# A change to a kernel

A Trainium2 kernel in Tile for eight cores. Each change is traced through the code before it is run; then its result is given, and at the end why.

## The inputs

From the reference program:

~~~python
D_MODEL = 1024
BATCH = 1
SEQ = 1024
DEPTH = 1
CONV_CH = D_MODEL
CONV_K = 31
HEAD_DIM = 128
N_HEADS = D_MODEL // HEAD_DIM
DELTA_W = N_HEADS * HEAD_DIM
SHORT_CONV = 5
N_DIR = 2
CHUNK = 64
D_FF = -(-8 * D_MODEL // (3 * 256)) * 256
PLE_DIM = 256
NORM_EPS = 1e-6
LN_EPS = 1e-5
IN_SIZES = (CONV_CH, CONV_CH, DELTA_W, DELTA_W, DELTA_W, DELTA_W,
            N_DIR * N_HEADS, N_DIR * N_HEADS, D_MODEL, D_MODEL)
IN_TOTAL = sum(IN_SIZES)
kernel_name = "hybrid_conformer_gdn_parallel_block"
_drawn_inputs = setup_float32
def setup_float32(seed: int = 0) -> dict:
    key = jax.random.key(0)
    ks = jax.random.split(key, 32)
    f32 = jnp.float32
    def nrm(k, shape, fan_in):
        return jax.random.normal(k, shape, f32) * (fan_in ** -0.5)
    def gain(k, shape):
        return 1.0 + 0.05 * jax.random.normal(k, shape, f32)
    def small(k, shape):
        return 0.01 * jax.random.normal(k, shape, f32)
    a_log = jnp.log(jax.random.uniform(ks[10], (DEPTH, N_DIR, N_HEADS), f32, 1.0, 16.0))
    dt = jnp.exp(jax.random.uniform(ks[11], (DEPTH, N_DIR, N_HEADS), f32,
                                    float(np.log(1e-3)), float(np.log(1e-1))))
    dt_bias = dt + jnp.log(-jnp.expm1(-dt))
    return {
        "x": jax.random.normal(ks[0], (BATCH, SEQ, D_MODEL), f32),
        "p": jax.random.normal(ks[1], (DEPTH, BATCH, SEQ, PLE_DIM), f32),
        "g_mix": gain(ks[2], (DEPTH, D_MODEL)),
        "w_in": nrm(ks[3], (DEPTH, D_MODEL, IN_TOTAL), D_MODEL),
        "conv_dw_w": nrm(ks[4], (DEPTH, CONV_K, CONV_CH), CONV_K),
        "conv_dw_b": small(ks[5], (DEPTH, CONV_CH)),
        "conv_ln_g": gain(ks[6], (DEPTH, CONV_CH)),
        "conv_ln_b": small(ks[7], (DEPTH, CONV_CH)),
        "w_conv_out": nrm(ks[8], (DEPTH, CONV_CH, D_MODEL), CONV_CH),
        "qkv_conv_w": nrm(ks[9], (DEPTH, SHORT_CONV, 3 * DELTA_W), SHORT_CONV),
        "a_log": a_log,
        "dt_bias": dt_bias,
        "delta_norm_g": gain(ks[12], (DEPTH, HEAD_DIM)),
        "w_delta_out": nrm(ks[13], (DEPTH, DELTA_W, D_MODEL), DELTA_W),
        "w_o": nrm(ks[14], (DEPTH, D_MODEL, D_MODEL), D_MODEL),
        "g_ffn": gain(ks[15], (DEPTH, D_MODEL)),
        "w_gate_up": nrm(ks[16], (DEPTH, D_MODEL, 2 * D_FF), D_MODEL),
        "w_down": nrm(ks[17], (DEPTH, D_FF, D_MODEL), D_FF),
        "g_pl": gain(ks[18], (DEPTH, D_MODEL)),
        "w_pl_gate": nrm(ks[19], (DEPTH, D_MODEL, D_MODEL), D_MODEL),
        "w_pl_proj": nrm(ks[20], (DEPTH, PLE_DIM, D_MODEL), PLE_DIM),
        "g_pl_proj": gain(ks[21], (DEPTH, D_MODEL)),
        "g_final": gain(ks[22], (D_MODEL,)),
    }
def setup_float32(seed=0):
    import zlib
    import numpy as np
    out = dict(_drawn_inputs(seed))
    spreads = {}
    factors = {'conv_dw_b': 8.0,
     'conv_ln_g': 2.96,
     'conv_ln_b': 28.544,
     'delta_norm_g': 4.071,
     'g_pl': 25.42,
     'g_pl_proj': 9.307,
     'g_ffn': 2.696}
    for name, (base, spread) in spreads.items():
        noise = np.random.default_rng([zlib.crc32(name.encode()), seed]).standard_normal(out[name].shape)
        drawn = base * np.exp(spread * noise) if base else spread * noise
        out[name] = __import__('jax').numpy.asarray(drawn.astype(out[name].dtype))
    for name, factor in factors.items():
        out[name] = (out[name] * factor).astype(out[name].dtype)
    return out
def setup_inputs():
    return {k: jnp.asarray(v).astype(jnp.bfloat16) for k, v in setup_float32(0).items()}
~~~

## The kernel

This version passes the check below. Parts that the changes do not touch are left out, as marked.

~~~python
import random
from contextlib import ExitStack
from concourse import mybir, bass
from concourse.libnrt import PhysicalAddress, get_dma_mask_from_physical, logical_to_physical_core_id
from concourse.masks import make_identity
BF = mybir.dt.bfloat16
F32 = mybir.dt.float32
I32 = mybir.dt.int32
A = mybir.AluOpType
ACTF = mybir.ActivationFunctionType
R = ("core_a", "core_b", "hbm")
def input_shard_spec():
    return {
        "conv_dw_w": (None, None, R),
        "conv_dw_b": (None, R),
        "a_log": (None, None, R),
        "dt_bias": (None, None, R),
        "p": (None, None, R, None),
    }
KB = 1024
LIVES = {}
def _life(names, size, a, b):
    for n in names.split():
        LIVES[n] = (size, a, b)
# ... lines 25 to 79 left out
_life("gfin", 2 * KB, 0, 12)
_life("xr2", 4 * KB, 9, 12)
_life("sqs", 4 * KB, 9, 11)
_life("identf rdg", 512, 9, 9)
_life("rB", 512, 10, 10)
_life("h2", 2 * KB, 9, 10)
_life("hb", 2 * KB, 9, 11)
_life("h3", 2 * KB, 11, 12)
_life("hh", 22 * 256, 10, 11)
_life("sg", 3 * KB, 10, 10)
# ... lines 90 to 158 left out
WEND = [8] * 4 + [9] * 2 + [10] * 11 + [11] * 6 + [12] * 2
WSTART = []
BUDGET = 192 * KB
LIMIT = 372 * KB // 2
def _starts():
    use = [sum(v[0] for v in LIVES.values() if v[1] <= p <= v[2]) for p in range(14)]
    lo = 2
    for i in range(25):
        while lo < WEND[i] and any(use[p] + 8 * KB > LIMIT for p in range(lo, WEND[i] + 1)):
            lo += 1
        WSTART.append(lo)
        for p in range(lo, WEND[i] + 1):
            use[p] += 8 * KB
        LIVES[f"w{i}"] = (8 * KB, lo, WEND[i])
_starts()
def _place():
    rnd = random.Random(1)
    for attempt in range(400):
        key = {n: (v[0] * (1 + v[2] - v[1])) * (1.0 if attempt == 0 else rnd.uniform(0.3, 1.7)) for n, v in LIVES.items()}
        done, off, top = [], {}, 0
        for n in sorted(LIVES, key=lambda n: (-key[n], n)):
            sz, a, b = LIVES[n]
            sz = -(-sz // 64) * 64
            busy = sorted((o, o + s) for o, s, a2, b2 in done if not (b2 < a or b < a2))
            o = 0
            for lo, hi in busy:
# ... lines 185 to 190 left out
        if top <= BUDGET:
            return off
    raise AssertionError("tiles do not fit")
class ActSets:
    def __init__(self, tc):
        self.tc, self.nc = tc, tc.nc
        self.prev_load = None
        self.cur = []
    def _dep(self, later, earlier):
        self.tc.add_manual_dep(
            later.ins, earlier.ins.name,
            mybir.DependencyInfo(mybir.DependencyClass.NoSync, mybir.DependencyReason.DATA),
            reason="activation table order")
    def switch(self, name):
        ld = self.nc.scalar.preload_act_table_set(name)
        for i in self.cur:
            self._dep(ld, i)
        if self.prev_load is not None and not self.cur:
            self._dep(ld, self.prev_load)
        self.prev_load = ld
        self.cur = []
    def __call__(self, out, in_, func, **kw):
        i = self.nc.scalar.activation(out=out, in_=in_, func=func, **kw)
        if self.prev_load is not None:
            self._dep(i, self.prev_load)
        self.cur.append(i)
        return i
def kernel(tc, ins, outs):
# ... lines 219 to 222 left out
    LNEXP, SILU = "natural_log_exp_and_others", "silu_and_others"
# ... lines 224 to 227 left out
    with es:
        const = es.enter_context(tc.sbuf_pool(name="const", bufs=1))
        ps = es.enter_context(tc.psum_pool(name="ps", bufs=6))
        big = es.enter_context(tc.sbuf_pool(name="big", bufs=1))
        offs = _place()
        def T(name, shape, dt, bufs=1):
            if name in offs:
                return big.tile(shape, dt, name=name, tag=name, bufs=bufs, offset=offs[name])
            return const.tile(shape, dt, name=name, tag=name, bufs=bufs)
        def bank(dt=F32, tag="g", shape=None):
            return ps.tile(shape or [128, 512], dt, tag=tag, bufs={"g": 5, "f": 2, "s": 1}[tag], name=tag)
# ... lines 239 to 244 left out
        def seg(off, name):
            t = T(name, [128, 8, 128], BF)
            sp.dma_start(out=t[:], in_=wi[:, bass.ds(pid * 128 + off, 128)].rearrange("(k p) c -> p k c", p=128))
            return t
# ... lines 249 to 274 left out
        H = [slice(0, 512), slice(512, 1024)]
        W = {}
        def behind(first, later):
            tc.add_manual_dep(later.ins, first.ins.name, mybir.DependencyInfo(mybir.DependencyClass.NoSync, mybir.DependencyReason.DATA), reason="issue order")
        def gate(i, dep):
            if dep is not None:
                tc.add_manual_dep(i.ins, dep.ins.name, mybir.DependencyInfo(mybir.DependencyClass.Sync, mybir.DependencyReason.DATA), reason="load behind an exchange")
        gates = {}
        prev_w = []
        def wload(out, in_, dep):
            i = sp.dma_start(out=out, in_=in_)
            if dep is not None:
                gate(i, dep)
            if prev_w:
                behind(prev_w[-1], i)
            prev_w.append(i)
        def stage(n, dep=None):
            dep = gates.get("late") if n > 8 else dep
            first8 = [i for i in range(25) if WSTART[i] == 8][:1]
            for i in range(25):
                if WSTART[i] != n:
                    continue
                t = T(f"w{i}", [128, 4096], BF)
                if n == 8:
                    dep = xc2_i if i in first8 else gate_mm
                if i < 6 or i >= 23:
                    name = ["w_conv_out", "w_delta_out", "w_o"][i // 2] if i < 6 else "w_pl_gate"
                    hf = i % 2 if i < 6 else i - 23
                    v = t[:].rearrange("p (k n) -> p k n", k=8)
                    wload(v, ins[name][0][:, hf * 512:(hf + 1) * 512].rearrange("(k p) n -> p k n", p=128), dep)
                elif i < 17:
                    c = i - 6
                    v = t[:].rearrange("p (k g n) -> p k g n", k=8, g=2)
                    for g in range(2):
                        wload(v[:, :, g, :], ins["w_gate_up"][0][:, g * 2816 + c * 256: g * 2816 + (c + 1) * 256].rearrange("(k p) n -> p k n", p=128), dep)
                else:
                    c = i - 17
                    m = 4 if c < 5 else 2
                    v = t[:].rearrange("p (k n) -> p k n", k=4)
                    wload(v[:, 0:m, :], ins["w_down"][0][c * 512:c * 512 + m * 128, :].rearrange("(k p) n -> p k n", p=128), dep)
                W[i] = v
        identb = const.tile([128, 128], BF, name="identb")
        make_identity(nc, identb[:])
        identf = const.tile([128, 128], F32, name="identf")
        pool_e.tensor_copy(out=identf[:], in_=identb[:])
        ident2 = const.tile([128, 128], BF, name="ident2")
        pool_e.tensor_scalar(out=ident2[:], in0=identb[:], scalar1=2.0, scalar2=None, op0=A.mult)
        onesb = const.tile([128, 128], BF, name="onesb")
        dve.memset(onesb[:], 1.0)
        onesd = const.tile([128, 128], BF, name="onesd")
        dve.memset(onesd[:], 1.0 / 1024.0)
        onesf = const.tile([128, 128], F32, name="onesf")
        dve.memset(onesf[:], 1.0)
        cst = const.tile([128, 4], F32, name="cst")
# ... lines 329 to 332 left out
        def rpow(out, in_):
            pool_e.tensor_scalar(out=out, in0=in_, scalar1=1e-6, scalar2=None, op0=A.add)
            pool_e.tensor_tensor(out=out, in0=out, in1=cst[:, 3:4], op=A.pow)
# ... lines 336 to 344 left out
        NEG = -30000.0
# ... lines 346 to 372 left out
        with tc.high_priority(offset=4000):
            for i in range(8):
                act.activation(out=scr[:], in_=xs_in[i][:], func=ACTF.Square, scale=1.0 / 32.0, accum_out=ms[:, i:i + 1])
                tp = bank(BF, "g", [128, 8, 128])
                for k in range(8):
                    xt = pe.transpose(tp[:, k, :], xs_in[i][:, k * 128:(k + 1) * 128], identb[:])
                    if i == 1 and k == 0:
                        behind(gp_i, xt)
                ev = dve.tensor_tensor(out=hT[:, :, i * 128:(i + 1) * 128], in0=tp[:], in1=gcol[:].unsqueeze(2).broadcast_to([128, 8, 128]), op=A.mult)
            st(rinv[:], ms[:], ACTF.Ln, bias=cst[:, 0:1])
            st(rinv[:], rinv[:], ACTF.Exp, scale=-0.5)
            rhl = T("rhl", [128, 2, 8], BF)
            dve.tensor_copy(out=rhl[:, 0], in_=rinv[:])
            behind(dve.tensor_tensor(out=rhl[:, 1], in0=rinv[:], in1=rhl[:, 0], op=A.subtract), ev)
            rb_first = None
            rBx = T("rBx", [128, 1024], F32)
            for hf in range(2):
                rb = bank(tag="f")
                for c4 in range(4):
                    for e in range(2):
                        rb_i = mm = pe.matmul(rb[:, c4 * 128:(c4 + 1) * 128], rhl[:, e, hf * 4 + c4:hf * 4 + c4 + 1].broadcast_to([128, 128]), identb[:], start=(c4 == 0 and e == 0), stop=(e == 1), skip_group_check=True)
                        if rb_first is None:
                            rb_first = mm
                act.copy(out=rBx[:, hf * 512:(hf + 1) * 512], in_=rb[:])
        stage(1)
        proj_last = {}
        def scaled(out, o, hf):
            a0, a1 = o[:], rBx[:, hf * 512:(hf + 1) * 512]
            if len(out.shape) == 3:
                a0, a1 = a0.rearrange("p (a b) -> p a b", a=4), a1.rearrange("p (a b) -> p a b", a=4)
            return dve.tensor_tensor(out=out, in0=a0, in1=a1, op=A.mult)
        def proj(w, hf, tag="g", after=None):
            o = bank(tag=tag)
            for k in range(8):
                mm = pe.matmul(o[:], w[:, k, :], hT[:, k, hf * 512:(hf + 1) * 512], start=(k == 0), stop=(k == 7))
                if k == 0 and after is not None:
                    behind(after, mm)
            proj_last[0] = mm
            return o
        pads = []
# ... lines 413 to 417 left out
        qk_p = [proj(wq, 0), proj(wk, 0)]
        behind(proj_last[0], rb_first)
        abp = bank(F32, "s", [128, 8, 32])
        for c in range(8):
            for k in range(8):
                ab_i = mm = pe.matmul(abp[:, c, :], hT[:, k, c * 128:(c + 1) * 128], wab[:, k, :], start=(c == 0 and k == 0), stop=(k == 7), skip_group_check=True)
                if c == 0 and k == 0:
                    behind(rb_i, mm)
        pq = bank(BF, "s", [128, 16])
        pq_i = pe.transpose(pq[:, 0:15], qtap[:], identb[0:15, 0:15])
        behind(ab_i, pq_i)
        prmq = T("prmq", [128, 15], F32)
        dve.tensor_copy(out=prmq[:], in_=pq[:, 0:15])
# ... lines 431 to 433 left out
        for hf in range(2):
            if hf:
                qk_p = [proj(wq, 1, after=pq_i), proj(wk, 1)]
            for pt, o in zip(pads, qk_p):
                scaled(pt[:, 2 + hf * 512:514 + hf * 512], o, hf)
        U = T("U", [128, 4, 8], F32)
# ... lines 440 to 445 left out
        AU = T("AU", [128, 4, 8], F32)
# ... lines 447 to 455 left out
        GG = bank(F32, "s", [128, 4, 8])
        for d in range(2):
            pe.matmul(GG[:, d, :], tri[:, d, :], gg[:, d, :], start=(d == 0), stop=True, skip_group_check=True)
        pe.matmul(GG[:, 2:4, :], onesf[:], gg[:], start=False, stop=True, skip_group_check=True)
        GS = T("GS", [128, 4, 8], F32)
        dve.tensor_copy(out=GS[:], in_=GG[:])
# ... lines 462 to 485 left out
        for hf in range(2):
            scaled(pads[2][:, 2 + hf * 512:514 + hf * 512], proj(wv, hf, "f"), hf)
        for hf in range(2):
            o = bank(tag="f")
            for c4 in range(4):
                c = hf * 4 + c4
                for t in range(5):
                    pe.matmul(o[:, c4 * 128:(c4 + 1) * 128], pads[2][:, c * 128 + t:c * 128 + t + 128], dsc[:, 10 + t, :], start=(c4 == 0 and t == 0), stop=(t == 4), skip_group_check=True)
            act.copy(out=vraw[:, hf * 4:hf * 4 + 4, :], in_=o[:])
        xr = T("xr", [128, 128], I32)
# ... lines 496 to 514 left out
        with tc.high_priority(offset=4000):
# ... lines 516 to 523 left out
            XP = T("XPt", [128, 5, 2, 8], F32)
# ... lines 525 to 535 left out
            EX = T("EX", [128, 5, 16], F32)
            st(EX[:].rearrange("p a b -> p (a b)"), XP[:].rearrange("p a b c -> p (a b c)"), ACTF.Exp)
            RC = T("RC", [128, 3, 2, 16], BF)
# ... lines 539 to 544 left out
            RCT = T("RCT", [96, 128], BF)
            rct_copy = dve.tensor_copy(out=RCT[:], in_=rtp[:])
        stage(3)
        with tc.high_priority(offset=4000):
# ... lines 549 to 552 left out
            KQ = T("KQ", [128, 16, 2, 128], BF)
            for g in range(4):
                pool_e.tensor_copy(out=Xg[g][:].rearrange("p a b c -> p (a b) c"), in_=identb[:].unsqueeze(1).broadcast_to([128, 8, 128]))
            for kind in (0, 1):
                for hf in range(2):
                    kk = bank()
                    src = kT if kind == 0 else qT
                    for c4 in range(4):
                        cs = slice((hf * 4 + c4) * 128, (hf * 4 + c4 + 1) * 128)
                        pe.matmul(kk[:, c4 * 128:(c4 + 1) * 128], kT[:, cs], src[:, cs], start=(c4 == 0), stop=True, skip_group_check=True)
                    for d in range(2):
                        eb = bank()
                        j0 = d * 8 + hf * 4
                        pe.matmul(eb[:], identb[:], mneg[:, d, kind, :].unsqueeze(1).broadcast_to([128, 4, 128]), start=True, stop=False, skip_group_check=True)
                        pe.matmul(eb[:], RCT[:], selx[:, 32 + j0:36 + j0, :].rearrange("p a b -> p (a b)"), start=False, stop=False, skip_group_check=True)
                        for c4 in range(4):
                            pe.matmul(eb[:, c4 * 128:(c4 + 1) * 128], selx[:, kind * 16 + j0 + c4, :], RCT[:], start=False, stop=True, skip_group_check=True)
                        E = T("E", [128, 512], BF, bufs=2)
                        e_exp.append(st(E[:], eb[:], ACTF.Exp))
                        if kind == 0:
                            dve.scalar_tensor_tensor(out=Ng[d * 2 + hf][:].rearrange("p a b -> p (a b)"), in0=kk[:], scalar=-1.0, in1=E[:], op0=A.mult, op1=A.mult)
                            dve.tensor_tensor(out=Ng[d * 2 + hf][:], in0=Ng[d * 2 + hf][:], in1=ident4[:], op=A.add)
                        else:
                            dve.tensor_tensor(out=KQ[:, j0:j0 + 4, 1, :], in0=kk[:].rearrange("p (a b) -> p a b", a=4), in1=E[:].rearrange("p (a b) -> p a b", a=4), op=A.mult)
        st.switch(SILU)
        pp = bank(BF, "s", [128, 112])
# ... lines 579 to 583 left out
        prm = const.tile([128, 80], F32, name="prm")
# ... lines 585 to 603 left out
        with tc.high_priority(offset=4000):
            st(vtok[:], vraw[:], ACTF.Silu)
        stage(4)
        with tc.high_priority(offset=4000):
            for l in range(7):
                b = 1 << l
                for g in range(4):
                    d = g // 2
                    N, X2 = Ng[g], Xg[g]
                    f, s_ = (0, 1) if d == 0 else (1, 0)
                    Xv = X2[:].rearrange("p x m (n two b) -> p x m n two b", two=2, b=b)
                    P = Pb[g][l % 2]
# ... lines 616 to 625 left out
                for g in range(4):
                    d = g // 2
                    X2 = Xg[g]
                    f, s_ = (0, 1) if d == 0 else (1, 0)
                    Xv = X2[:].rearrange("p x m (n two b) -> p x m n two b", two=2, b=b)
                    P = Pb[g][l % 2]
# ... lines 632 to 634 left out
                    for m in range(4):
                        if l < 6:
                            pe.matmul(xv[:, 0, m], X2[:, 1, m, :], Pv[:, m, :, f, :], start=(m == 0), stop=True, skip_group_check=True)
                        pe.matmul(xv[:, 1, m], P[:, m, :], Xv[:, 1, m, :, s_, :], start=(m == 0 and l == 6), stop=True, skip_group_check=True)
                    x4 = X2[:].rearrange("p x m (n two b) -> p x (m n) two b", two=2, b=b)
                    o4 = xb[:].rearrange("p (x n b) -> p x n b", x=2, b=b)
                    if l < 6:
                        (dve.tensor_copy if g == 3 else act.copy)(out=x4[:, 0, :, f, :], in_=o4[:, 0])
                    (dve.tensor_copy if g == 1 else act.copy)(out=x4[:, 1, :, s_, :], in_=o4[:, 1])
        with tc.high_priority(offset=4000):
            VK = T("VK", [128, 16, 2, 128], BF)
            DQ = T("DQ", [128, 16, 128], BF)
            for j in range(16):
                c = j % 8
                behind(rct_copy, dve.tensor_scalar(out=VK[:, j, 0, :], in0=vtok[:, c, :], scalar1=EX[:, 4, j:j + 1], scalar2=None, op0=A.mult))
                pool_e.tensor_scalar(out=VK[:, j, 1, :], in0=ktok[:, c, :], scalar1=EX[:, 0, j:j + 1], scalar2=-1.0, op0=A.mult, op1=A.mult)
                behind(e_exp[3], act.activation(out=KQ[:, j, 0, :], in_=ktok[:, c, :], func=ACTF.Copy, scale=EX[:, 2, j:j + 1]))
                pool_e.tensor_scalar(out=DQ[:, j, :], in0=identb[:], scalar1=EX[:, 1, j:j + 1], scalar2=None, op0=A.mult)
        sendc = T("sendc", [128, 8, 128], BF)
        send2 = T("send2", [128, 8, 128], BF)
        zs = T("zs", [128, 1024], BF)
        for hf in range(2):
            scaled(zs[:, H[hf]], proj(wz, hf, "f"), hf)
            st(zs[:, H[hf]], zs[:, H[hf]], ACTF.Silu)
        dve.tensor_scalar(out=zs[:], in0=zs[:], scalar1=prm[:, 47:48], scalar2=None, op0=A.mult)
        ptok = T("ptok", [128, 256], BF)
        sp.dma_start(out=ptok[:], in_=ins["p"][0][0])
        wpp = T("wpp", [128, 2, 1024], BF)
        sp.dma_start(out=wpp[:], in_=ins["w_pl_proj"][0].rearrange("(k p) n -> p k n", p=128))
        gpp = T("gpp", [128, 1024], BF)
        sp.dma_start(out=gpp[:], in_=ins["g_pl_proj"][0].partition_broadcast(128))
        tp = bank(BF, "f", [128, 2, 128])
        for k in range(2):
            pe.transpose(tp[:, k, :], ptok[:, k * 128:(k + 1) * 128], identb[:])
        pT = T("pT", [128, 2, 128], BF)
        act.copy(out=pT[:], in_=tp[:])
        pss = T("pss", [128, 4], F32)
        scr3 = T("scr3", [128, 512], BF)
        pl = T("pl", [128, 1024], F32)
        for hf in range(2):
            o = bank(tag="f")
            for k in range(2):
                pe.matmul(o[:], pT[:, k, :], wpp[:, k, hf * 512:(hf + 1) * 512], start=(k == 0), stop=(k == 1))
            act.copy(out=pl[:, H[hf]], in_=o[:])
            act.activation(out=scr3[:], in_=pl[:, H[hf]], func=ACTF.Square, scale=1.0 / 32.0, accum_out=pss[:, hf:hf + 1])
        pool_e.tensor_scalar(out=pss[:, 2:3], in0=pss[:, 0:1], scalar1=pss[:, 1:2], scalar2=1e-6, op0=A.add, op1=A.add)
        pool_e.tensor_tensor(out=pss[:, 3:4], in0=pss[:, 2:3], in1=cst[:, 3:4], op=A.pow)
        pool_e.tensor_scalar(out=pss[:, 3:4], in0=pss[:, 3:4], scalar1=0.5, scalar2=None, op0=A.mult)
        for hf in range(2):
            dve.scalar_tensor_tensor(out=pl[:, H[hf]], in0=pl[:, H[hf]], scalar=pss[:, 3:4], in1=gpp[:, H[hf]], op0=A.mult, op1=A.mult)
        for hf in range(2):
            o = bank(tag="f")
            for m in range(8):
                for c in range(4):
                    pe.matmul(o[32 * c:32 * c + 32, :], wcv[:, c * 8 + m, :], Xc[:, c, 4 * m + hf * 512:4 * m + hf * 512 + 512], start=(m == 0), stop=(m == 7), tile_position=(0, 32 * c))
            dve.tensor_scalar(out=sendc[:, hf * 4:hf * 4 + 4, :], in0=o[:].rearrange("p (a b) -> p a b", a=4), scalar1=prm[:, 31:32], scalar2=None, op0=A.add)
        stage(5)
        gotc = T("gotc", [128, 8, 128], BF)
        with tc.collective(replica_groups=G8, shared_outs=[gotc[:]], sems=1) as cc:
            (r,) = cc.sems
            n = cc.remote_dma_broadcast_einops(gotc[:], sendc[:], remote_sem=r, rearrange="R P S F -> S P R F")
            cc.wait_inc(r, n, acquire=[gotc[:]])
        with tc.high_priority(offset=2000):
            cv = gotc[:]
            mp = bank(F32, "s", [128, 128])
            for k in range(8):
                mp_i = pe.matmul(mp[:], onesd[:], gotc[:, k, :], start=(k == 0), stop=(k == 7))
            xc = T("xc", [128, 8, 128], BF)
            xc_i = dve.tensor_tensor(out=xc[:], in0=cv, in1=mp[:].unsqueeze(1).broadcast_to([128, 8, 128]), op=A.subtract)
            xsq = T("xsq", [128, 8, 128], BF)
            act.activation(out=xsq[:], in_=xc[:], func=ACTF.Square)
            vp = bank(F32, "s", [128, 1])
            for k in range(8):
                vp_i = pe.matmul(vp[:], xsq[:, k, :], onesd[:, 0:1], start=(k == 0), stop=(k == 7))
            vcol = T("vcol", [128, 2], F32)
            rsd = T("rsd", [128, 128], F32)
            dve.tensor_scalar(out=vcol[:, 0:1], in0=vp[:], scalar1=1e-5, scalar2=None, op0=A.add)
            pool_e.tensor_tensor(out=vcol[:, 1:2], in0=vcol[:, 0:1], in1=cst[:, 3:4], op=A.pow)
            dve.tensor_scalar(out=rsd[:], in0=identf[:], scalar1=vcol[:, 1:2], scalar2=None, op0=A.mult)
            rp = bank(F32, "s", [128, 128])
            rp_i = pe.matmul(rp[:], onesf[:], rsd[:], start=True, stop=True)
            xc2_i = dve.tensor_tensor(out=xc[:], in0=xc[:], in1=rp[:].unsqueeze(1).broadcast_to([128, 8, 128]), op=A.mult)
        sendg = T("sendg", [128, 8, 2, 128], BF)
        for g, w in ((0, wsa), (1, wsb)):
            for hf in range(2):
                sgv = sendg[:, hf * 4:hf * 4 + 4, g, :]
                scaled(sgv, proj(w, hf, "f", [[None, mp_i], [None, vp_i]][g][hf]), hf)
                tanh_i = st(sgv, sgv, ACTF.Tanh, scale=0.5)
        cn = T("cn", [128, 8, 128], BF)
        with tc.high_priority(offset=2000):
            for k in range(8):
                cn_i = st(cn[:, k, :], xc[:, k, :], ACTF.Silu, scale=prm[:, 48 + k:49 + k], bias=prm[:, 56 + k:57 + k])
                if k == 4:
                    behind(tanh_i, cn_i)
        first_mm, last_mm = {}, {}
        def chmajor(w, src, hf, tag="g"):
            o = bank(tag=tag)
            for n4 in range(4):
                for k in range(8):
                    mm = pe.matmul(o[:, n4 * 128:(n4 + 1) * 128], W[w[hf]][:, k, n4 * 128:(n4 + 1) * 128], src[:, k, :], start=(n4 == 0 and k == 0), stop=(k == 7), skip_group_check=True)
                    first_mm.setdefault(w[hf], mm)
                    last_mm[w[hf]] = mm
            return o[:].rearrange("p (a b) -> p a b", a=4)
        stage(6)
        with tc.high_priority(offset=4000):
            UW = VK
            AQ = T("AQ", [128, 16, 2, 128], BF)
            order = []
            for i in range(4):
                order += [(0, 2 * i), (1, 6 - 2 * i)]
            def make_aq(n, d, c):
                j = d * 8 + c
                o2 = bank()
                o2v = o2[:].rearrange("p (e a b) -> p e a b", e=2, a=2)
                for e in range(2):
                    pe.matmul(o2v[:, e, 1], qtok[:, c + e, :], DQ[:, j + e, :], start=(e == 0), stop=False, skip_group_check=True)
                for e in range(2):
                    pe.matmul(o2v[:, e], UW[:, j + e, 1, :], KQ[:, j + e], start=False, stop=True, skip_group_check=True)
                (dve.tensor_copy if n % 2 else act.copy)(out=AQ[:, j:j + 2], in_=o2v)
            for n, (d, c) in enumerate(order):
                j = d * 8 + c
                g, m = d * 2 + c // 4, c % 4
                o = bank()
                for e in range(2):
                    pe.matmul(o[:, e * 256:(e + 1) * 256], Xg[g][:, 1, m + e, :], VK[:, j + e].rearrange("p a b -> p (a b)"), start=(e == 0), stop=True, skip_group_check=True)
                ov = o[:].rearrange("p (e a b) -> p e a b", e=2, a=2)
                (act.copy if n % 2 else dve.tensor_copy)(out=UW[:, j:j + 2], in_=ov)
                if n >= 2:
                    make_aq(n - 2, *order[n - 2])
            for n in (6, 7):
                make_aq(n, *order[n])
        stage(7)
        with tc.high_priority(offset=4000):
            S = [T(f"S{d}", [128, 8, 128], BF) for d in range(2)]
            for step in range(7):
                for d in range(2):
                    c = step if d == 0 else 7 - step
                    nx = c + 1 if d == 0 else c - 1
                    j = d * 8 + c
                    o = bank(F32, "g", [128, 128])
                    pe.matmul(o[:], KQ[:, j, 0, :], UW[:, j, 0, :], start=True, stop=(step == 0))
                    if step:
                        pe.matmul(o[:], AQ[:, j, 0, :], S[d][:, c, :], start=False, stop=True)
                    if step:
                        dve.scalar_tensor_tensor(out=S[d][:, nx, :], in0=S[d][:, c, :], scalar=EX[:, 3, j:j + 1], in1=o[:], op0=A.mult, op1=A.add)
                    else:
                        act.copy(out=S[d][:, nx, :], in_=o[:])
        with tc.high_priority(offset=4000):
            ob_ = []
            for hf in range(2):
                o = bank()
                for c4 in range(4):
                    c = hf * 4 + c4
                    first = c4 == 0
                    oc = o[:, c4 * 128:(c4 + 1) * 128]
                    for d in range(2):
                        j = d * 8 + c
                        pe.matmul(oc, UW[:, j, 0, :], KQ[:, j, 1, :], start=first, stop=False, skip_group_check=True)
                        first = False
                        if not (c == 0 and d == 0) and not (c == 7 and d == 1):
                            pe.matmul(oc, S[d][:, c, :], AQ[:, j, 1, :], start=False, stop=True, skip_group_check=True)
                ob_.append(o)
            sso = bank(F32, "g", [128, 8])
            osqs = []
            for hf in range(2):
                osq = T("osq", [128, 512], BF, bufs=2)
                act.activation(out=osq[:], in_=ob_[hf][:], func=ACTF.Square)
                for c4 in range(4):
                    pe.matmul(sso[:, hf * 4 + c4:hf * 4 + c4 + 1], osq[:, c4 * 128:(c4 + 1) * 128], onesb[:, 0:1], start=(hf == 0 and c4 == 0), stop=True, skip_group_check=True)
            oz = T("oz", [128, 2, 512], F32)
            dve.tensor_tensor(out=oz[:, 0], in0=ob_[0][:], in1=zs[:, H[0]], op=A.mult)
            orr = T("orr", [128, 2, 8], F32)
            dve.tensor_scalar(out=orr[:, 0, :], in0=sso[:], scalar1=1.0 / 128.0, scalar2=1e-6, op0=A.mult, op1=A.add)
            pool_e.tensor_tensor(out=orr[:, 1, :], in0=orr[:, 0, :], in1=cst[:, 3:4].broadcast_to([128, 8]), op=A.pow)
            oz_i = dve.tensor_tensor(out=oz[:, 1], in0=ob_[1][:], in1=zs[:, H[1]], op=A.mult)
            rbs = []
            for hf in range(2):
                dg = T("dg", [128, 4, 128], BF, bufs=2)
                dg_i = dve.tensor_tensor(out=dg[:], in0=ident4[:], in1=orr[:, 1, hf * 4:hf * 4 + 4].unsqueeze(2).broadcast_to([128, 4, 128]), op=A.mult)
                rbo = bank()
                pe.matmul(rbo[:], onesb[:], dg[:].rearrange("p a b -> p (a b)"), start=True, stop=True)
                rbs.append(rbo)
                behind(xc_i, dg_i)
            for hf in range(2):
                send_i = dve.tensor_tensor(out=send2[:, hf * 4:hf * 4 + 4, :], in0=oz[:, hf].rearrange("p (a b) -> p a b", a=4), in1=rbs[hf][:].rearrange("p (a b) -> p a b", a=4), op=A.mult)
            behind(oz_i, xc_i)
            behind(send_i, xc2_i)
        yT = T("yT", [128, 8, 128], BF)
        xown = T("xown", [128, 1024], BF)
        got2 = T("got2", [128, 8, 128], BF)
        with tc.collective(replica_groups=G8, shared_outs=[got2[:]], sems=1) as cc:
            (r,) = cc.sems
            n = cc.remote_dma_broadcast_einops(got2[:], send2[:], remote_sem=r, rearrange="R P S F -> S P R F")
            cc.wait_inc(r, n, acquire=[got2[:]])
        gotg = T("gotg", [128, 8, 2, 128], BF)
        with tc.collective(replica_groups=G8, shared_outs=[gotg[:]], sems=1) as cc:
            (r,) = cc.sems
            n = cc.remote_dma_broadcast_einops(gotg[:].rearrange("p r a b -> p r (a b)"), sendg[:].rearrange("p r a b -> p r (a b)"), remote_sem=r, rearrange="R P S F -> S P R F")
            cc.wait_inc(r, n, acquire=[gotg[:]])
        t2s = []
        with tc.high_priority(offset=4000):
            for hf in range(2):
                o = chmajor((2, 3), got2, hf)
                t2 = T("t2", [128, 4, 128], F32, bufs=2)
                t2_i = dve.scalar_tensor_tensor(out=t2[:], in0=gotg[:, hf * 4:hf * 4 + 4, 1, :], scalar=1.0, in1=o, op0=A.add, op1=A.mult)
                t2s.append(t2)
                if hf == 0:
                    gate_mm = gates["late"] = t2_i
                    wload(xown[:], x[bass.ds(pid * 128, 128), :], xc2_i)
                    stage(8, gate_mm)
        for hf in range(2):
            o = chmajor((0, 1), cn, hf, "f")
            t1 = T("t1", [128, 4, 128], F32, bufs=2)
            t1_i = dve.scalar_tensor_tensor(out=t1[:], in0=gotg[:, hf * 4:hf * 4 + 4, 0, :], scalar=1.0, in1=o, op0=A.add, op1=A.mult)
            if hf:
                behind(y_i, t1_i)
            y_i = dve.tensor_tensor(out=yT[:, hf * 4:hf * 4 + 4, :], in0=t1[:], in1=t2s[hf][:], op=A.add)
        behind(rp_i, first_mm[2])
        behind(last_mm[3], first_mm[0])
        stage(9)
        xr2 = T("xr2", [128, 1024], F32)
        nst = T("nst", [128, 3, 4], F32)
        def half_T(hf, gcol, dst, i, src, sc, after=None, before=None):
            hb = T("hb", [128, 512], BF, bufs=2)
            act.activation(out=hb[:], in_=src, func=ACTF.Copy, scale=sc)
            sq = T("sqs", [128, 512], F32, bufs=2)
            act.activation(out=sq[:], in_=src, func=ACTF.Square, scale=sc / 32.0, accum_out=nst[:, i, hf:hf + 1])
            if hf == 0:
                pool_e.tensor_scalar(out=nst[:, i, 2:3], in0=nst[:, i, 0:1], scalar1=1e-6, scalar2=None, op0=A.add)
            tp = bank(BF, "g", [128, 4, 128])
            for k in range(4):
                tr = pe.transpose(tp[:, k, :], hb[:, k * 128:(k + 1) * 128], identb[:])
                if k == 0 and after is not None:
                    behind(after, tr)
            if before is not None:
                behind(tr, before)
            return dve.tensor_tensor(out=dst[:, hf * 4:hf * 4 + 4, :], in0=tp[:], in1=prm[:, gcol + hf * 4:gcol + hf * 4 + 4].unsqueeze(2).broadcast_to([128, 4, 128]), op=A.mult)
        def rstd(i):
            pool_e.tensor_scalar(out=nst[:, i, 2:3], in0=nst[:, i, 2:3], scalar1=nst[:, i, 1:2], scalar2=None, op0=A.add)
            pool_e.tensor_tensor(out=nst[:, i, 3:4], in0=nst[:, i, 2:3], in1=cst[:, 3:4], op=A.pow)
            return nst[:, i, 3:4]
        h2 = T("h2", [128, 8, 128], BF)
        xo = []
        mms = []
        for hf in range(2):
            o = bank()
            pe.matmul(o[:], ident2[:], xown[:, H[hf]], start=True, stop=False)
            for k in range(8):
                mms.append(pe.matmul(o[:], yT[:, k, :], W[4 + hf][:, k, :], start=False, stop=(k == 7)))
            xo.append(o)
        for hf in range(2):
            half_T(hf, 64, h2, 0, xo[hf][:], 0.5, mms[12] if hf == 0 else None, mms[14] if hf == 0 else None)
        for hf in range(2):
            dve.tensor_scalar(out=xr2[:, H[hf]], in0=xo[hf][:], scalar1=0.5, scalar2=None, op0=A.mult)
        r0 = rstd(0)
        rdg = T("rdg", [128, 128], F32)
        dve.tensor_scalar(out=rdg[:], in0=identf[:], scalar1=r0, scalar2=None, op0=A.mult)
        rB = T("rB", [128, 128], F32)
        rb = bank(F32, "s", [128, 128])
        rbm = pe.matmul(rb[:], onesf[:], rdg[:], start=True, stop=True)
        act.copy(out=rB[:], in_=rb[:])
        stage(10)
        hh = T("hh", [128, 22, 128], BF)
        for c in range(11):
            o = bank()
            ov = o[:].rearrange("p (g a b) -> p g a b", g=2, a=2)
            first = True
            for g in range(2):
                for a in range(2):
                    for k in range(8):
                        fm = pe.matmul(ov[:, g, a], W[6 + c][:, k, g, a * 128:(a + 1) * 128], h2[:, k, :], start=first, stop=(k == 7), skip_group_check=True)
                        first = False
            if c == 0:
                behind(fm, rbm)
            gu = T("gu", [128, 2, 2, 128], F32, bufs=3)
            dve.tensor_tensor(out=gu[:].rearrange("p g a b -> p (g a) b"), in0=o[:].rearrange("p (x b) -> p x b", b=128), in1=rB[:].unsqueeze(1).broadcast_to([128, 4, 128]), op=A.mult)
            sg = T("sg", [128, 2, 128], F32, bufs=3)
            st(sg[:], gu[:, 0], ACTF.Silu)
            dve.tensor_tensor(out=hh[:, 2 * c:2 * c + 2, :], in0=gu[:, 1], in1=sg[:], op=A.mult)
        stage(11)
        gfin = T("gfin", [128, 1024], BF)
        h3 = T("h3", [128, 8, 128], BF)
        do, dmm = [], []
        for hf in range(2):
            o = bank()
            for f in range(22):
                mm = pe.matmul(o[:], hh[:, f, :], W[17 + f // 4][:, f % 4, H[hf]], start=(f == 0), stop=(f == 21))
                dmm.append(mm)
            do.append(o)
        for hf in range(2):
            o = do[hf]
            dve.tensor_tensor(out=xr2[:, H[hf]], in0=o[:], in1=xr2[:, H[hf]], op=A.add)
            half_T(hf, 72, h3, 1, xr2[:, H[hf]], 1.0, dmm[30] if hf == 0 else None, dmm[34] if hf == 0 else None)
            dve.tensor_tensor(out=xr2[:, H[hf]], in0=xr2[:, H[hf]], in1=pl[:, H[hf]], op=A.add)
        r1 = rstd(1)
        rh = T("rh", [128, 1], F32)
        pool_e.tensor_scalar(out=rh[:], in0=r1, scalar1=0.5, scalar2=None, op0=A.mult)
        stage(12)
        wload(gfin[:], ins["g_final"][:].partition_broadcast(128), gate_mm)
        ob = T("ob", [128, 1024], BF)
        po = [bank() for hf in range(2)]
        for kk in range(2):
            for hf in range(2):
                for k in range(kk * 4, kk * 4 + 4):
                    pe.matmul(po[hf][:], h3[:, k, :], W[23 + hf][:, k, :], start=(k == 0), stop=(k == 7))
        tg = T("tg", [128, 1024], F32)
        fst = T("fst", [128, 4], F32)
        cq = [slice(n * 256, (n + 1) * 256) for n in range(4)]
        t_i, s_i = [], []
        for n, cs in enumerate(cq):
            t_i.append(st(tg[:, cs], po[n // 2][:, (n % 2) * 256:(n % 2) * 256 + 256], ACTF.Tanh, scale=rh[:]))
            e = pool_e if n == 1 else dve
            e.tensor_tensor(out=tg[:, cs], in0=tg[:, cs], in1=pl[:, cs], op=A.mult)
            l_i = e.tensor_tensor(out=tg[:, cs], in0=tg[:, cs], in1=xr2[:, cs], op=A.add)
            sq = T("sqf", [128, 256], F32, bufs=2)
            s_i.append(act.activation(out=sq[:], in_=tg[:, cs], func=ACTF.Square, scale=1.0 / 32.0, accum_out=nst[:, 2, 1:2] if n == 3 else fst[:, n:n + 1]))
            if n == 0:
                pool_e.tensor_scalar(out=nst[:, 2, 0:1], in0=fst[:, 0:1], scalar1=1e-6, scalar2=None, op0=A.add)
            if n == 2:
                pool_e.tensor_scalar(out=nst[:, 2, 2:3], in0=nst[:, 2, 0:1], scalar1=fst[:, 1:2], scalar2=fst[:, 2:3], op0=A.add, op1=A.add)
        behind(t_i[1], s_i[0])
        behind(t_i[3], s_i[2])
        for n, cs in enumerate(cq):
            behind(l_i, dve.tensor_tensor(out=tg[:, cs], in0=tg[:, cs], in1=gfin[:, cs], op=A.mult))
        r2 = rstd(2)
        dve.tensor_scalar(out=ob[:, cq[0]], in0=tg[:, cq[0]], scalar1=r2, scalar2=None, op0=A.mult)
        act.activation(out=ob[:, cq[1]], in_=tg[:, cq[1]], func=ACTF.Copy, scale=r2)
        dve.tensor_scalar(out=ob[:, cq[2]], in0=tg[:, cq[2]], scalar1=r2, scalar2=None, op0=A.mult)
        dve.tensor_scalar(out=ob[:, cq[3]], in0=tg[:, cq[3]], scalar1=r2, scalar2=None, op0=A.mult)
        every = T("every", [128, 8, 1024], BF)
        NP = 4
        with tc.collective(replica_groups=G8, shared_outs=[every[:]], sems=NP) as cc:
            for arm in tc.SwitchCoreId([mybir.EngineType.Pool], n=512):
                base = arm.logical - arm.logical % 8
                me = arm.logical % 8
                phys = [logical_to_physical_core_id(base + d, node_id_4=arm.node_id_4, trn_type="TRN2") for d in range(8)]
                pa = PhysicalAddress.from_phys(phys[0], node_id=arm.node_id_4)
                m = get_dma_mask_from_physical(phys[me], phys[0])
                for q in range(NP):
                    cs = slice(q * (1024 // NP), (q + 1) * (1024 // NP))
                    cc.remote_dma_fused([bass.RemoteDMATransfer(dma_engine_mask=m, src=ob[:, cs], dst=bass.Dst(every[:, me, cs], rid=pa.rid, pnc=pa.pnc, write_sem=cc.sems[q].sem))])
                if me == 0:
                    tot = sum(bin(get_dma_mask_from_physical(p_, phys[0])).count("1") for p_ in phys)
                    for q in range(NP):
                        cs = slice(q * (1024 // NP), (q + 1) * (1024 // NP))
                        cc.wait_inc(cc.sems[q], tot, acquire=[every[:, :, cs]])
        with tc.If(pid == 0):
            for q in range(NP):
                cs = slice(q * (1024 // NP), (q + 1) * (1024 // NP))
                sp.dma_start(out=outs[0][0][:, cs].rearrange("(r p) f -> p r f", p=128), in_=every[:, :, cs])
~~~

## The check

Each version is built for the chip and then run in the instruction-level simulator with its race detector on. The run must end, and the outputs must be finite and agree with the reference within bounds. A version can fail by a data race, a semaphore race, a deadlock, NaN or inf, wrong values, a read of memory that it has not written, or a refusal by the build. The simulator fills memory that was never written with NaN and refuses most reads of bytes that still belong to an earlier tile. Tile gives a tile its slot at its first write; tiles of one tag take their slots in the order in which the code first writes them, while other ready work may be reordered; a deadlock over slots is found when the kernel is built.

## Change 1, to the kernel above

~~~diff
--- before.py
+++ after.py
@@ -839,7 +839,7 @@
                 t2_i = dve.scalar_tensor_tensor(out=t2[:], in0=gotg[:, hf * 4:hf * 4 + 4, 1, :], scalar=1.0, in1=o, op0=A.add, op1=A.mult)
                 t2s.append(t2)
                 if hf == 0:
-                    gate_mm = gates["late"] = t2_i
+                    gate_mm = gates["late"] = tanh_i
                     wload(xown[:], x[bass.ds(pid * 128, 128), :], xc2_i)
                     stage(8, gate_mm)
         for hf in range(2):
@@ -854,6 +854,7 @@
         stage(9)
         xr2 = T("xr2", [128, 1024], F32)
         nst = T("nst", [128, 3, 4], F32)
+        first_tr = {}
         def half_T(hf, gcol, dst, i, src, sc, after=None, before=None):
             hb = T("hb", [128, 512], BF, bufs=2)
             act.activation(out=hb[:], in_=src, func=ACTF.Copy, scale=sc)
@@ -864,10 +865,13 @@
             tp = bank(BF, "g", [128, 4, 128])
             for k in range(4):
                 tr = pe.transpose(tp[:, k, :], hb[:, k * 128:(k + 1) * 128], identb[:])
-                if k == 0 and after is not None:
-                    behind(after, tr)
+                if k == 0:
+                    ftr = tr
+                    if after is not None:
+                        behind(after, tr)
             if before is not None:
                 behind(tr, before)
+            first_tr[i, hf] = ftr
             return dve.tensor_tensor(out=dst[:, hf * 4:hf * 4 + 4, :], in0=tp[:], in1=prm[:, gcol + hf * 4:gcol + hf * 4 + 4].unsqueeze(2).broadcast_to([128, 4, 128]), op=A.mult)
         def rstd(i):
             pool_e.tensor_scalar(out=nst[:, i, 2:3], in0=nst[:, i, 2:3], scalar1=nst[:, i, 1:2], scalar2=None, op0=A.add)
@@ -924,7 +928,7 @@
         for hf in range(2):
             o = do[hf]
             dve.tensor_tensor(out=xr2[:, H[hf]], in0=o[:], in1=xr2[:, H[hf]], op=A.add)
-            half_T(hf, 72, h3, 1, xr2[:, H[hf]], 1.0, dmm[30] if hf == 0 else None, dmm[34] if hf == 0 else None)
+            half_T(hf, 72, h3, 1, xr2[:, H[hf]], 1.0, dmm[30] if hf == 0 else None, dmm[40] if hf == 0 else None)
             dve.tensor_tensor(out=xr2[:, H[hf]], in0=xr2[:, H[hf]], in1=pl[:, H[hf]], op=A.add)
         r1 = rstd(1)
         rh = T("rh", [128, 1], F32)
@@ -936,7 +940,9 @@
         for kk in range(2):
             for hf in range(2):
                 for k in range(kk * 4, kk * 4 + 4):
-                    pe.matmul(po[hf][:], h3[:, k, :], W[23 + hf][:, k, :], start=(k == 0), stop=(k == 7))
+                    mm = pe.matmul(po[hf][:], h3[:, k, :], W[23 + hf][:, k, :], start=(k == 0), stop=(k == 7))
+                    if kk == 0 and hf == 0 and k == 3:
+                        behind(mm, first_tr[1, 1])
         tg = T("tg", [128, 1024], F32)
         fst = T("fst", [128, 4], F32)
         cq = [slice(n * 256, (n + 1) * 256) for n in range(4)]
~~~

### Trace

1. Hunks in order.
 - Hunk 1: `gate_mm = gates["late"]` becomes `tanh_i`. This touches the Sync edges of the weight loads from stage 8 on that `gate_mm` or `gates["late"]` gates, and of `gfin`.
 - Hunk 2: a Python dict `first_tr`.
 - Hunk 3: `half_T` keeps the first transpose of its tile `tp` (PSUM, tag "g") in `first_tr[i, hf]`.
 - Hunk 4: for `i=1, hf=0`, `before` moves from `dmm[34]` to `dmm[40]`.
 - Hunk 5: the matmul with `kk=0, hf=0, k=3` into `po[0]` (tag "g") is placed before `first_tr[1, 1]` on TensorE.

2. Hunk 1, the name. `tanh_i = st(sgv, sgv, ACTF.Tanh, scale=0.5)` runs four times. The last value is that of `g=1, hf=1`, and `st.__call__` returns the activation, so `.ins` exists as it does for `xc2_i`. It is assigned long before `stage(8, gate_mm)`.

3. Does the earlier gate let a load overwrite a live buffer? The gate is not the guard of bytes. The WAR edges of the tiles are tracked from their accesses, and each w tile also waits for the release of what lay there. A weight load writes only its own `w{i}`. Its readers, the matmuls on `W[i]`, carry RAW edges on the DMA. An added Sync edge that moves earlier removes none of these.

4. Could an earlier load claim bytes before a phase-7 tile such as `oz` or `dg` has been written? `wload` chains every load with `behind(prev_w[-1], i)`. The chain runs through `wload(xown[:], ..., xc2_i)`, which is ahead of every stage 8 load. `behind(send_i, xc2_i)` puts `xc2_i` after `send_i`, the last DVE write of `send2`, which needs `rbs`, `dg`, `oz` and `orr`. So the first writes of those phase-7 tiles are scheduled before any stage 8 load.

5. Stage 9 and later loads were gated on the first `t2_i`, and now they are not. Phase-8 tiles such as `t1` could still be unwritten when such a load becomes ready. Under the old gate `t1` was unwritten too, since it follows `t2_i` of `hf=0`. Which offsets coincide depends on `_place` and on lifetimes that are partly left out, so no failure can be derived here. It remains a risk of slots, not of data.

6. Can the gate form a cycle? `tanh_i` needs `sendg`, `rBx`, `hT` and `wsb`, and its projection is placed behind `vp_i`, which needs `xsq`, `xc` and `gotc`. None of these reads anything that `stage(8)` and later loads write. `behind(tanh_i, cn_i)` at `k == 4` points away from it. No cycle there.

7. Hunk 4 by hand. `dmm` has 44 entries: 0 to 21 go to `do[0]`, 22 to 43 to `do[1]`. The first transpose of `tp(1,0)` comes after `dmm[30]` and its last before `dmm[40]`. The transposes need `hb`, hence the DVE add on `do[0]`, hence only `dmm[21]`. That add does not need `do[1]`. The "g" order is `do[0]`, `do[1]`, `tp(1,0)`, and `dmm[22]` has already opened `do[1]` when `tp(1,0)` opens. This edge is satisfiable. Both ends of the edge are TensorE instructions in different tiles, so no accumulation group shares the bank.

8. Hunk 3: the call with `i=0` also stores its entries, harmlessly. With `i=1` the entries are (1,0) and (1,1). `ftr` is set at `k == 0`, so it is the transpose that first writes `tp`.

9. Hunk 5, data edges. The named matmul reads `h3[:, 3, :]`, written by `half_T(0,...)` into `dst[:, 0:4, :]`, and `W[23]`. It needs nothing of `h3[:, 4:8]`. The second trip, `kk=1`, needs `h3[:, 4:8]` and thus `tp(1,1)`. On data alone the order `po[0]` k=0..3, then `tp(1,1)`, then `po[0]` k=4..7 is possible. PSUM bits: the transpose goes to its own bank, so `po[0]`'s partial sum keeps its `has_written` bits; the Trainium skill's PSUM page confines a clear to the bank written.

10. Hunk 5, slots. In `half_T`, `tp = bank(BF, "g", [128, 4, 128])`. For the final projection, `po = [bank() for hf in range(2)]`, where `bank` defaults to `tag="g"`. Both are therefore of one tag with `bufs=5`. The code's sequence of first writes in that tag is:
 - `do[0]` at `dmm[0]`
 - `do[1]` at `dmm[22]`
 - `tp(1,0)`
 - `tp(1,1)`, first written by `first_tr[1, 1]`
 - `po[0]`, first written by its matmul k=0
 - `po[1]`

11. Does anything let `po[0]` open before `tp(1,1)`? Tiles of one tag are first written in code order, so the k=0 matmul of `po[0]` waits for `first_tr[1, 1]`. The new line `behind(mm, first_tr[1, 1])` makes `first_tr[1, 1]` wait for the k=3 matmul of `po[0]`. That matmul accumulates onto `po[0]` and comes after k=0. The circle is `first_tr[1,1]` → `po[0]` k=3 → `po[0]` k=0 → `first_tr[1,1]`. The five slots do not help, because the order of opening, not the count of free banks, closes it.

12. Do older edges of the kernel show the same inversion inside a tag? `behind(proj_last[0], rb_first)` puts a "g" tile before an "f" tile. `behind(last_mm[3], first_mm[0])` puts "g" before "f", and code order agrees. `behind(fm, rbm)` puts "g" before "s". `mms[12]` and `dmm[30]` sit in tiles opened before `tp` in the code. None of the printed ones turns two first writes of one tag around, so none is in conflict with the new one.

13. Weighing. The gate move and the `dmm[40]` edge leave all data waits in place, with only a small residual slot risk from the hidden offsets. The edge from `po[0]` to `tp(1,1)` contradicts the first-write order of tag "g" on every schedule. It would be met at scheduling, before any value is computed. The forecast is a deadlock found at the build.

Verdict before the run: it deadlocks (chance of passing: 20 in 100).

### Result

The version deadlocked.

~~~text
concourse.bass_interp.DeadlockException: Deadlock detected!
Tile every_2680 (needed by I-2681, InstRemoteDMABroadcastHostgenTriggerAnt from kernel.py::972) is waiting for a slot of tag 'every' (without tag= or offset=, a tile's tag is its name) of pool 'big' (bufs=1); live tiles on the bytes of that tag's free slots: w23_2072.
If tiles on the same bytes must be live at the same time, give one of them other bytes, for example with offset= or a larger ring window.
Core 0, ins I-2616, InstMatmult from kernel.py::867 deadlocked waiting for instruction I-2633, InstMatmult from kernel.py::943 to start in instruction I-2616
Core 0, ins I-2617, InstMatmult from kernel.py::867 deadlocked waiting for instruction I-2616, InstMatmult from kernel.py::867 to start in instruction I-2617
Core 0, ins I-2618, InstMatmult from kernel.py::867 deadlocked waiting for instruction I-2617, InstMatmult from kernel.py::867 to start in instruction I-2618
Core 0, ins I-2620, InstTensorTensor from kernel.py::875 deadlocked waiting for instruction I-2619, InstMatmult from kernel.py::867 to complete in instruction I-2620
Core 0, ins I-2620, InstTensorTensor from kernel.py::875 deadlocked waiting for instruction I-2616, InstMatmult from kernel.py::867 to complete in instruction I-2620
Core 0, ins I-2620, InstTensorTensor from kernel.py::875 deadlocked waiting for instruction I-2617, InstMatmult 
~~~

## Trying a fix

Step 11 found it: I-2616 (line 867) is `first_tr[1, 1]`, I-2633 (line 943) the k=3 matmul; `every` waits for `w23` only downstream, and the message is cut. Line `behind(mm, first_tr[1, 1])` needs `po[0]` opened outside tag "g"; tag "f" is idle by then.

~~~diff
--- before.py
+++ after.py
@@ -937,5 +937,5 @@
         wload(gfin[:], ins["g_final"][:].partition_broadcast(128), gate_mm)
         ob = T("ob", [128, 1024], BF)
-        po = [bank() for hf in range(2)]
+        po = [bank(tag="f") for hf in range(2)]
         for kk in range(2):
             for hf in range(2):
~~~

With `po` in tag "f", `po[0]` no longer waits for `tp(1,1)`, and its first four matmuls need only the first half of `h3` and `W[23]`. Both "f" slots are free once the two `t1` products have read them; the total stays 5+2+1=8 banks. Ids I-2620 to I-2633 leave no room for weight loads in `stage(12)`, so `w23` should not wait on `hb`. The earlier `tanh_i` gate remains the risk, since values and races were never checked. Chance of passing: 85 in 100.

The patched version passed the check.

The patched version passed, which confirms the tag cure; every order edge of the change stays, and no data wait is added. The words "needs `po[0]` opened outside tag "g"" are too strong: opening it in "g" ahead of `tp(1,1)` in the code would also agree with the edge. That `w23` avoids `hb` was inferred from ids, since some lifetimes are left out. The `tanh_i` gate had no run alone, and the patched version was not run on a chip.

## Why change 1 failed

The rule that decides the case is Tile's: tiles of one tag are first written in code order, whatever the number of free slots. An added order edge may not turn two such first writes around. Before the change no edge led from a matmul of `po` to a transpose of `half_T`, so the transposes of `tp(1,1)` could open their bank first and the final projection could follow.

On a chip. The build stops while the instructions are being ordered, so no program exists and nothing reaches a chip.

The trace in hindsight. The forecast was right, and by the reported cause. Steps 10 and 11 decided it, and they hold. Step 5 left open whether the earlier gate meets a slot conflict at hidden offsets, and it rested on lines that are left out. The patched version keeps `gates["late"] = tanh_i` and `dmm[40]`, so in the schedule built for that version neither one deadlocks or races.

To carry over. When an added order edge puts a matmul of a PSUM tile that the code first writes later ahead of the first write of a tile that the code first writes earlier, check whether both share a tag; if they do, the code order of first writes closes a cycle however many slots are free.
